# A change to a kernel

A Trainium2 kernel in raw Bass. Each change is traced through the code before it is run; then its result is given, and at the end why.

## The inputs

From the reference program:

~~~python
D_MODEL = 1024
BATCH = 1
SEQ = 1024
DEPTH = 1
DEC_BATCH = 8
DEC_SEQ = 1
PAST_LEN = 8192
PAGE_SIZE = 128
HGRN_HEADS = 8
HGRN_DK = 128
HGRN_F = HGRN_HEADS * HGRN_DK
HGRN_DV = D_MODEL // HGRN_HEADS
HGRN_V = HGRN_HEADS * HGRN_DV
HGRN_CHUNK = 64
LRU_WIDTH = D_MODEL
LRU_BLOCKS = 8
LRU_BW = LRU_WIDTH // LRU_BLOCKS
LRU_C = 8.0
CONV_W = 4
D_FF = 2816
EPS = 1e-6
IN_SPLITS = (HGRN_F, HGRN_F, HGRN_V, HGRN_V, LRU_WIDTH, LRU_WIDTH, D_MODEL, D_MODEL)
IN_WIDTH = HGRN_F * 2 + HGRN_V * 2 + LRU_WIDTH * 2 + D_MODEL * 2
kernel_name = "hgrn2_rglru_gated_macaron_step"
_drawn_inputs = setup_inputs
def setup_inputs(seed: int = 0) -> dict:
    key = jax.random.key(seed)
    ks = jax.random.split(key, 32)
    f32 = jnp.float32
    nrm = lambda k, shape, s: (jax.random.normal(k, shape, f32) * s)
    gain = lambda k, shape: 1.0 + 0.05 * jax.random.normal(k, shape, f32)
    u = jax.random.uniform(ks[20], (DEPTH, LRU_WIDTH), f32, 0.9, 0.999)
    sl = u ** (1.0 / LRU_C)
    lam = jnp.log(sl) - jnp.log1p(-sl)
    return {
        "x_prompt": nrm(ks[0], (BATCH, SEQ, D_MODEL), 1.0),
        "x_sample": nrm(ks[1], (DEC_BATCH, DEC_SEQ, D_MODEL), 1.0),
        "state_hgrn": nrm(ks[2], (DEPTH, DEC_BATCH, HGRN_HEADS, HGRN_DK, HGRN_DV), 0.5),
        "state_lru": nrm(ks[3], (DEPTH, DEC_BATCH, LRU_WIDTH), 0.5),
        "state_conv": nrm(ks[4], (DEPTH, DEC_BATCH, CONV_W - 1, LRU_WIDTH), 1.0),
        "ffn1_norm": gain(ks[5], (DEPTH, D_MODEL)),
        "ffn1_w_gate": nrm(ks[6], (DEPTH, D_MODEL, D_FF), D_MODEL ** -0.5),
        "ffn1_w_up": nrm(ks[7], (DEPTH, D_MODEL, D_FF), D_MODEL ** -0.5),
        "ffn1_w_down": nrm(ks[8], (DEPTH, D_FF, D_MODEL), D_FF ** -0.5),
        "mix_norm": gain(ks[9], (DEPTH, D_MODEL)),
        "w_in": nrm(ks[10], (DEPTH, D_MODEL, IN_WIDTH), D_MODEL ** -0.5),
        "hgrn_lower_bounds": nrm(ks[11], (DEPTH + 1, HGRN_F), 0.1),
        "hgrn_out_norm": gain(ks[12], (DEPTH, HGRN_V)),
        "conv_w": nrm(ks[13], (DEPTH, CONV_W, LRU_WIDTH), CONV_W ** -0.5),
        "conv_b": nrm(ks[14], (DEPTH, LRU_WIDTH), 0.01),
        "lru_w_a": nrm(ks[15], (DEPTH, LRU_BLOCKS, LRU_BW, LRU_BW), LRU_BW ** -0.5),
        "lru_b_a": nrm(ks[16], (DEPTH, LRU_WIDTH), 0.01),
        "lru_w_x": nrm(ks[17], (DEPTH, LRU_BLOCKS, LRU_BW, LRU_BW), LRU_BW ** -0.5),
        "lru_b_x": nrm(ks[18], (DEPTH, LRU_WIDTH), 0.01),
        "lru_lambda": lam,
        "w_a_up": nrm(ks[21], (DEPTH, HGRN_V, D_MODEL), HGRN_V ** -0.5),
        "w_b_up": nrm(ks[22], (DEPTH, LRU_WIDTH, D_MODEL), LRU_WIDTH ** -0.5),
        "w_out": nrm(ks[23], (DEPTH, D_MODEL, D_MODEL), D_MODEL ** -0.5),
        "ffn2_norm": gain(ks[24], (DEPTH, D_MODEL)),
        "ffn2_w_gate": nrm(ks[25], (DEPTH, D_MODEL, D_FF), D_MODEL ** -0.5),
        "ffn2_w_up": nrm(ks[26], (DEPTH, D_MODEL, D_FF), D_MODEL ** -0.5),
        "ffn2_w_down": nrm(ks[27], (DEPTH, D_FF, D_MODEL), D_FF ** -0.5),
        "final_norm": gain(ks[28], (D_MODEL,)),
    }
def setup_inputs(seed=0):
    import zlib
    import numpy as np
    out = dict(_drawn_inputs(seed))
    spreads = {}
    factors = {'hgrn_out_norm': 3.738, 'lru_b_a': 22.194, 'lru_b_x': 8.0, 'ffn2_norm': 3.013}
    for name, (base, spread) in spreads.items():
        noise = np.random.default_rng([zlib.crc32(name.encode()), seed]).standard_normal(out[name].shape)
        drawn = base * np.exp(spread * noise) if base else spread * noise
        out[name] = __import__('jax').numpy.asarray(drawn.astype(out[name].dtype))
    for name, factor in factors.items():
        out[name] = (out[name] * factor).astype(out[name].dtype)
    return out
~~~

## The kernel

This version passes the check below. Parts that the changes do not touch are left out, as marked.

~~~python
from contextlib import ExitStack
import concourse.bass as bass
from concourse import mybir
ALU = mybir.AluOpType
ACT = mybir.ActivationFunctionType
F32 = mybir.dt.float32
F32R = mybir.dt.float32r
BF16 = mybir.dt.bfloat16
U8 = mybir.dt.uint8
P = 128
D = 1024
KT = D // P
SEQ = 1024
DEC = 8
T = SEQ + DEC
NT = 3
TG = T // NT
# ... lines 18 to 47 left out
def tg(t):
    return slice(t * TG, (t + 1) * TG)
def wait(eng, sem, value):
    if not (isinstance(value, int) and value <= 0):
        eng.wait_ge(sem, value)
# ... lines 53 to 64 left out
def split_hi(act, k, slab, slot):
    act.wait_ge(k.slab_loaded[slab.buf], slab.pair * 16 + 16)
    act.activation(k.w_hi[slot][:, :], k.raw[slab.buf][:, :], ACT.Copy).then_inc(k.slab_hi, 1)
def split_lo(dve, k, slab, slot):
    dve.wait_ge(k.slab_hi, slab.done)
    dve.tensor_tensor(k.w_lo[slot][:, :], k.raw[slab.buf][:, :], k.w_hi[slot][:, :].bitcast(F32),
                      ALU.subtract).then_inc(k.slab_ready, 1)
# ... lines 72 to 83 left out
def norm_square(act, k, s, t, m):
    n = KT * t + m
    s.x_ready(act, t, m)
    if n >= 4:
        if (n - 4) % KT == KT - 1:
            act.wait_ge(s.mean_ready, (n - 4) // KT + 1)
        else:
            act.wait_ge(s.added, 6 * ((n - 4) // KT) + max((n - 4) % KT, 1))
    act.activation(s.square[n % 4][:, :], s.x[:, m, tg(t)], ACT.Square).then_inc(s.squared, 1)
def norm_rstd(act, k, s, t):
    act.wait_ge(s.mean_ready, t + 1)
    act.activation(s.rstd[:, tg(t)], k.bank[s.bank][:, 0:TG], ACT.Ln, bias=k.eps[:, 0:1]).then_inc(s.rstd_step, 1)
    act.wait_ge(s.rstd_step, 2 * t + 1)
    act.activation(s.rstd[:, tg(t)], s.rstd[:, tg(t)], ACT.Exp, scale=-0.5).then_inc(s.rstd_step, 1)
# ... lines 98 to 107 left out
def norm_add(eng, k, s, t, m):
    eng.wait_ge(s.squared, KT * t + m + 1)
    if m > 1:
        eng.wait_ge(s.added, 6 * t + m - 1)
    before = s.square[0] if m == 1 else s.sumsq[t % 2]
    eng.tensor_tensor(s.sumsq[t % 2][:, :], before[:, :], s.square[m % 4][:, :], ALU.add).then_inc(s.added, 1)
def norm_gpsimd(pool, k, s):
    for t in range(NT):
        wait(pool, s.mean_ready, t - 1)
        for m in range(1, KT - 1):
            norm_add(pool, k, s, t, m)
def norm_mean(pe, k, s, t):
    out = k.bank[s.bank][:, 0:TG]
    wait(pe, s.rstd_step, 2 * t - 1)
    pe.wait_ge(s.added, 6 * (t + 1))
    pe.matmul(out, k.ones_d[:, :], s.sumsq[t % 2][:, :], start=True, stop=False)
    pe.wait_ge(s.squared, KT * (t + 1))
    pe.matmul(out, k.ones_d[:, :], s.square[(KT - 1) % 4][:, :], start=False, stop=True).then_inc(s.mean_ready, 1)
def norm_apply(dve, k, s, t, m):
    if m == 0:
        dve.wait_ge(s.rstd_step, 2 * t + 2)
    dve.scalar_tensor_tensor(k.y[:, m, tg(t)], s.x[:, m, tg(t)], k.vec[:, s.gain, m:m + 1],
                             s.rstd[:, tg(t)], ALU.mult, ALU.mult).then_inc(s.h_ready, 1)
# ... lines 131 to 174 left out
def head_square_scalar(act, k, n1, n):
# ... lines 176 to 179 left out
    act.activation(n1.square[n % KT][:, :], n1.x[:, m, half(h)], ACT.Square).then_inc(n1.squared, 1)
# ... lines 181 to 185 left out
def head_mean(pe, k, n1, h):
    wait(pe, n1.rstd_step, 2 * h - 1)
    for n in range(KT * h, KT * h + KT):
        if n < KT and n % 2:
            pe.wait_ge(n1.squared_vector, n // 2 + 1)
        else:
            pe.wait_ge(n1.squared, n // 2 + 1 if n < KT else n - KT // 2 + 1)
# ... lines 193 to 203 left out
def block_part(part):
    return (slice(0, HW), slice(0, TG), slice(TG, HW))[part]
# ... lines 206 to 210 left out
    m, here, at = 2 * kappa + e, block_part(part), token_part(h, part)
# ... lines 212 to 218 left out
def head_high(act, k, s, j, kappa, part=ALL):
# ... lines 220 to 229 left out
    act.activation(s.blk_hi[j][:, kappa, here], src[:, kappa, here], ACT.Copy)\
        .then_inc(s.norm.early_hi if part == EARLY else s.norm.block_hi, 1)
def head_low(dve, k, s, j, kappa, part=ALL):
# ... lines 233 to 235 left out
    low = dve.tensor_tensor(s.blk_lo[j][:, kappa, here], src[:, kappa, here], s.blk_hi[j][:, kappa, here].bitcast(F32),
                            ALU.subtract)
# ... lines 238 to 246 left out
def head_tees(dve, k, s, kappa):
# ... lines 248 to 250 left out
    dve.tensor_tensor(t1[:, kappa, :], t3[:, kappa, :], t1[:, kappa, :], ALU.subtract).then_inc(n.tees, 1)
    dve.tensor_tensor(t3[:, kappa, :], t3[:, kappa, :], t2[:, kappa, :], ALU.subtract).then_inc(n.tees, 1)
    dve.wait_ge(n.tees, 4 * kappa + 2)
    dve.tensor_tensor(t2[:, kappa, :], t2[:, kappa, :], t1[:, kappa, :], ALU.subtract).then_inc(n.tees, 1)
    dve.wait_ge(n.tees, 4 * kappa + 3)
    dve.tensor_tensor(t4[:, kappa, :], t4[:, kappa, :], t2[:, kappa, :], ALU.subtract).then_inc(n.tees, 1)
def ffn_tensor(pe, k, s):
# ... lines 258 to 314 left out
    def down(i, last=False):
# ... lines 316 to 318 left out
        for t in range(NT):
            pe.wait_ge(s.hidden_lo, i * 4 + (3 if t == 0 else 4))
            for m in range(KT):
                n = 8 * t + m
                wait(pe, s.down_used, i * 24 + (n - 3))
                if first and n in (0, 2):
                    pe.wait_ge(s.silu if n == 0 else s.hidden, 4)
                for f in range(2):
                    done = three(pe, k.bank[DOWN_BANKS[n % 4]][:, 0:TG], ffn_weight(s, base + 2 * (m // 4) + f, m % 4),
                                 (s.hid_hi[:, f, tg(t)], s.hid_lo[:, f, tg(t)]), f == 0, f == 1)
# ... lines 329 to 345 left out
def unit_high(act, k, s, i, u):
# ... lines 347 to 371 left out
    act.activation(s.u_hi[u % 6][:, :], src, ACT.Copy).then_inc(s.unit_hi, 1)
def unit_low(dve, k, s, i, u):
# ... lines 374 to 389 left out
    dve.tensor_tensor(s.u_lo[u % 6][:, :], src, s.u_hi[u % 6][:, :].bitcast(F32), ALU.subtract).then_inc(s.unit_lo, 1)
def unit_sums(dve, k, s, i, n, places):
    s1, s3, s2, s4 = (t[:, :] for t in s.sum)
    (a11, a12), (a21, a22) = ([r[:, columns(b)] for b in range(2)] for r in k.raw)
    for place in places:
# ... lines 395 to 397 left out
        elif place == 1:
            slab_here(dve, k, s, i, 2 * n)
            out, a, b, op = s3, a21, a11, ALU.subtract
        elif place == 2:
            dve.wait_ge(s.sums, eights(i, 4 * n + 1))
            out, a, b, op = s2, s1, a11, ALU.subtract
        else:
            dve.wait_ge(s.sums, eights(i, 4 * n + 3))
            out, a, b, op = s4, a12, s2, ALU.subtract
# ... lines 407 to 411 left out
def hidden_high(act, k, s, i, n):
    f, h = hidden_part(i, n)
    act.wait_ge(s.hidden, i * 4 + (n + 1))
    act.activation(s.hid_hi[:, f, half(h)], s.gt[:, f, half(h)], ACT.Copy).then_inc(s.hidden_hi, 1)
def hidden_low(dve, k, s, i, n):
    f, h = hidden_part(i, n)
    dve.wait_ge(s.hidden_hi, i * 4 + (n + 1))
    dve.tensor_tensor(s.hid_lo[:, f, half(h)], s.gt[:, f, half(h)], s.hid_hi[:, f, half(h)].bitcast(F32),
                      ALU.subtract).then_inc(s.hidden_lo, 1)
def ffn_scalar(act, k, s):
# ... lines 422 to 451 left out
    def snap(i, up, n):
# ... lines 453 to 456 left out
        act.activation(halves(s.snap_t[n][:, :]), both(k, pair), ACT.Copy).then_inc(s.snap, 1)
# ... lines 458 to 506 left out
def ffn_vector(dve, k, s):
# ... lines 508 to 539 left out
        at = (0, 2, 1)[n]
# ... lines 541 to 556 left out
    def add(i, t, m):
        dve.wait_ge(s.down_ready, i * 24 + (8 * t + m + 1))
        dve.scalar_tensor_tensor(s.x[:, m, tg(t)], k.bank[DOWN_BANKS[(8 * t + m) % 4]][:, 0:TG], 0.5, s.x[:, m, tg(t)],
# ... lines 560 to 692 left out
def pair_high(act, k, s, j, c, p, first=False):
# ... lines 694 to 698 left out
    act.activation(s.u_hi[p][:, :], pair_source(k, s, p), ACT.Copy).then_inc(s.unit_hi, 1)
def pair_low(dve, k, s, j, c, p):
    dve.wait_ge(s.unit_hi, seven(j, c, p + 1))
    dve.tensor_tensor(s.u_lo[p][:, :], pair_source(k, s, p), s.u_hi[p][:, :].bitcast(F32), ALU.subtract)\
        .then_inc(s.unit_lo, 1)
def pair_sums(dve, k, s, j, c, places):
    s1, s3, s2, s4 = (t[:, :] for t in s.sum)
    (a11, a12), (a21, a22) = ([r[:, columns(b)] for b in range(2)] for r in k.raw)
    for place in places:
# ... lines 708 to 710 left out
        elif place == 1:
            row_slab(dve, k, j, c, 0)
            out, a, b, op = s3, a21, a11, ALU.subtract
        elif place == 2:
            dve.wait_ge(s.sums, four_of(j, c, 1))
            out, a, b, op = s2, s1, a11, ALU.subtract
        else:
            dve.wait_ge(s.sums, four_of(j, c, 3))
            out, a, b, op = s4, a12, s2, ALU.subtract
        dve.tensor_tensor(out, a, b, op).then_inc(s.sums, 1)
def snap(act, k, s, j, c, n):
    act.wait_ge(s.prod, seven(j, c, (1, 3, 4)[n]))
    act.activation(halves(s.snap_t[n][:, :]), both(k, (c, c, 1 - c)[n]), ACT.Copy).then_inc(s.snap, 1)
def mix(dve, k, s, j, c, n, to):
    at = (0, 2, 1)[n]
# ... lines 726 to 729 left out
def pair_tensor(pe, k, s, j, c, after, first=False):
# ... lines 731 to 762 left out
def plain_high(act, k, s, u):
    row = (u // 2) % 2
    row_slab(act, k, 0, u // 4, row)
    act.activation(s.u_hi[u][:, :], k.raw[row][:, columns(u % 2)], ACT.Copy).then_inc(s.unit_hi, 1)
def plain_low(dve, k, s, u):
    dve.wait_ge(s.unit_hi, u + 1)
    dve.tensor_tensor(s.u_lo[u][:, :], k.raw[(u // 2) % 2][:, columns(u % 2)], s.u_hi[u][:, :].bitcast(F32),
                      ALU.subtract).then_inc(s.unit_lo, 1)
# ... lines 771 to 826 left out
def plain_scalar(act, k, s):
    n = s.norm
    def read(n):
        tile, h = (0, 1, 3, 2, 0, 1, 2, 3)[n], n // 4
        to = (s.f, s.q, s.vb, s.sg)[tile]
        function = (ACT.Sigmoid, ACT.Silu, ACT.Copy, ACT.Silu)[tile]
# ... lines 833 to 864 left out
    for n in range(14):
        add(n)
        if n in (1, 2, 3, 4, 8, 9, 11, 12):
            plain_low(dve, k, s, (1, 2, 3, 4, 8, 9, 11, 12).index(n))
    for step in range(8):
        j, kappa = (B11, B21)[step // 4], step % 4
        head_fresh(dve, k, s, j, kappa, EARLY)
        if step < 5:
            add(14 + 2 * step)
        if kappa:
            head_low(dve, k, s, j, kappa - 1, EARLY)
        if step < 5:
            add(15 + 2 * step)
        if kappa == KAPPAS - 1:
            head_low(dve, k, s, j, kappa, EARLY)
def plain_vector(dve, k, s):
    def lows(j):
        for kappa in range(KAPPAS):
            head_low(dve, k, s, j, kappa)
    for j in (B11, B21):
        for kappa in range(KAPPAS + 1):
            if kappa < KAPPAS:
                head_fresh(dve, k, s, j, kappa, LATE)
            if kappa:
                head_low(dve, k, s, j, kappa - 1, LATE)
    for kappa in range(KAPPAS + 1):
        if kappa < KAPPAS:
            for j in (B12, B22):
                head_fresh(dve, k, s, j, kappa)
        if kappa:
            for j in (B12, B22):
                head_low(dve, k, s, j, kappa - 1)
    dve.wait_ge(k.reset_ready, 2)
    dve.wait_ge(k.consts_loaded, 16)
    dve.tensor_copy(k.mask[:, :], k.consts[:, 3, :]).then_inc(s.zeroed, 1)
    for n in range(2):
        dve.memset(s.sc[n][:, :], 0.0).then_inc(s.zeroed, 1)
    for kappa in range(KAPPAS):
        head_tees(dve, k, s, kappa)
    affine(dve, k, s, 0, first=True)
    pair_sums(dve, k, s, 1, 0, range(4))
    for p in (0, 1):
        pair_low(dve, k, s, 1, 0, p)
    cumulate(dve, k, s, 0)
    lows(T2)
    keys(dve, k, s, 0)
    lows(T3)
    queries(dve, k, s, 0, first=True)
    for p in (2, 3):
        pair_low(dve, k, s, 1, 0, p)
    lows(T1)
def log_decay(act, k, s, j):
    act.wait_ge(s.f_ready, j * 1 + 1)
    act.activation(s.b[:, :], s.f[:, 0:SEQ], ACT.Ln).then_inc(s.logf, 1)
def exp_decay(act, k, s, j):
    act.wait_ge(s.cum, j * 1 + 1)
    act.activation(s.ke[:, 0:SEQ], s.b[:, :], ACT.Exp, scale=-1.0).then_inc(s.exp_minus, 1)
    act.activation(s.b[:, :], s.b[:, :], ACT.Exp).then_inc(s.exp_plus, 1)
def affine(dve, k, s, j, first=False):
    if first:
        dve.wait_ge(s.first_used, 5)
    else:
        dve.wait_ge(s.shaped, j * 5 - 3)
    dve.tensor_scalar(s.f[:, :], s.f[:, :], k.par[:, 1, bass.ds(j, 1)], k.par[:, 0, bass.ds(j, 1)],
                      ALU.mult, ALU.add).then_inc(s.f_ready, 1)
def cumulate(dve, k, s, j):
    dve.wait_ge(s.f_ready, j * 1 + 1)
    dve.tensor_copy(s.el[:, 16:24], s.f[:, SEQ:T]).then_inc(s.el_ready, 1)
    dve.wait_ge(s.logf, j * 1 + 1)
    dve.tensor_tensor_scan(s.b[:, :], k.reset[:, :], s.b[:, :], 0.0, ALU.mult, ALU.add).then_inc(s.cum, 1)
def keys(dve, k, s, j):
# ... lines 936 to 941 stand in the diff
def queries(dve, k, s, j, first=False):
    dve.wait_ge(s.exp_plus, j * 1 + 1)
    dve.tensor_copy(s.el[:, 0:16], s.b[:, CHUNK - 1:SEQ:CHUNK]).then_inc(s.el_ready, 1)
    if first:
        dve.wait_ge(s.first_used, 6)
    else:
        dve.wait_ge(s.shaped, j * 5 - 2)
        dve.wait_ge(s.taken, one_of(j, 0))
        dve.wait_ge(s.gated, j * 1)
    dve.tensor_copy(s.qe[:, SEQ:T], s.q[:, SEQ:T]).then_inc(s.qe_s, 1)
    dve.wait_ge(s.el_ready, j * 2 + 2)
    dve.wait_ge(s.qe_s, j * 1 + 1)
    dve.tensor_tensor(s.qe[:, 0:SEQ], s.q[:, 0:SEQ], s.b[:, :], ALU.mult).then_inc(s.qe_ready, 1)
def core_tensor(pe, k, s, h, n):
    def chunk_keys(n):
        tok = slice(n * P, (n + 1) * P)
        wait(pe, s.kt_used, h * 9 + n)
        pe.transpose(k.bank[4][:, 0:P], s.ke[:, tok], k.ident[:, :]).then_inc(s.kt_ready, 1)
        wait(pe, s.sc_used, h * 8 + n)
        pe.matmul(k.bank[5][:, 0:P], s.ke[:, tok], s.qe[:, tok], start=True, stop=True).then_inc(s.sc_ready, 1)
    def updates(n):
        pe.wait_ge(s.kt_used, h * 9 + (n + 1))
        wait(pe, s.u_used, h * 16 + 2 * n)
        for c in range(2):
            pe.matmul(k.bank[6][:, c * P:(c + 1) * P], s.kt[n % 2][:, c, :], s.v[:, n, :], start=True, stop=True)\
                .then_inc(s.u_ready, 1)
    def output(n):
        pe.wait_ge(s.state, h * 17 + (2 * n + 2))
        pe.wait_ge(s.sc_used, h * 8 + (n + 1))
        wait(pe, s.o_used, h * 9 + n)
        o = k.bank[7]
        for c in range(2):
            cols = slice(n * P + c * CHUNK, n * P + (c + 1) * CHUNK)
            pe.matmul(o[:, c * CHUNK:(c + 1) * CHUNK], s.s[(2 * n + c) % 4][:, :], s.qe[:, cols],
                      start=c == 0, stop=False, skip_group_check=True)
        pe.matmul(o[:, 0:P], s.v[:, n, :], s.sc[n % 2][:, :], start=False, stop=True, skip_group_check=True)\
            .then_inc(s.o_ready, 1)
    if n == 1:
        pe.wait_ge(s.v_ready, h * 3 + 3)
    if 1 <= n < 9:
        updates(n - 1)
    if 2 <= n < 10:
        output(n - 2)
    if n == 0:
        pe.wait_ge(s.ke_ready, h * 1 + 1)
        pe.wait_ge(s.qe_ready, h * 1 + 1)
        pe.wait_ge(s.v_ready, h * 3 + 1)
    if n < 8:
        chunk_keys(n)
    if n == 8:
        pe.wait_ge(s.kt_used, h * 9 + 8)
        pe.transpose(k.bank[4][0:DEC, 0:P], s.ke[:, SEQ:T], k.ident[:, :]).then_inc(s.kt_ready, 1)
    if n in (9, 10):
        q = n - 9
        pe.wait_ge(s.kt_used, h * 9 + 9)
        pe.wait_ge(s.vm_ready, h * 2 + (q + 1))
        pe.wait_ge(s.u_used, h * 16 + 16)
        pe.wait_ge(s.sc_used, h * 8 + 8)
        pe.matmul(k.bank[6 - q][:, 0:4 * P], s.kt[0][0:DEC, 0, :], s.vm[0:DEC, :, :], start=True, stop=True)\
            .then_inc(s.u_ready, 1)
    if n == 11:
        pe.wait_ge(s.ss_new, h * 8 + 8)
        pe.wait_ge(s.o_used, h * 9 + 8)
        for b in range(DEC):
            last = pe.matmul(k.bank[7][:, b:b + 1], s.ss[:, b, :], s.qe[:, SEQ + b:SEQ + b + 1], start=True, stop=True)
# ... lines 1007 to 1017 stand in the diff
    else:
        pe.wait_ge(s.taken, one_of(j, -1))
        pe.wait_ge(s.mixed, three_of(j, -1, 1))
        pe.wait_ge(s.ln, j * 3 - 3)
    pe.transpose(k.bank[5][0:DEC, 0:P], s.vb[:, SEQ:T], k.ident[:, :]).then_inc(s.vt_ready, 1)
    for n in range(TILES):
        last = pe.transpose(k.bank[6 + n // 4][:, (n % 4) * P:(n % 4 + 1) * P], s.vb[:, n * P:(n + 1) * P],
                            k.ident[:, :])
        if n % 4 == 3:
            last.then_inc(s.vt_ready, 1)
def core_scalar(act, k, s, h, n):
    if 1 <= n < 9:
        m = n - 1
        act.wait_ge(s.u_ready, h * 18 + (2 * m + 2))
        for c in range(2):
            if m >= 2:
                act.wait_ge(s.state, h * 17 + (2 * m - 1))
            act.activation(s.ue[m % 2][:, c, :], k.bank[6][:, c * P:(c + 1) * P], ACT.Identity,
                           scale=s.el[:, 2 * m + c:2 * m + c + 1]).then_inc(s.u_used, 1)
    if n < 9:
        act.wait_ge(s.kt_ready, h * 9 + (n + 1))
        if n >= 2:
            act.wait_ge(s.u_ready, h * 18 + 2 * (n - 1))
        if n < 8:
            act.activation(s.kt[n % 2][0:CHUNK, 0, :], k.bank[4][0:CHUNK, 0:P], ACT.Copy)
            act.activation(s.kt[n % 2][CHUNK:P, 1, :], k.bank[4][CHUNK:P, 0:P], ACT.Copy).then_inc(s.kt_used, 1)
        else:
            act.activation(s.kt[0][0:DEC, 0, :], k.bank[4][0:DEC, 0:P], ACT.Copy).then_inc(s.kt_used, 1)
def core_turned(act, k, s, h):
    for n in range(3):
        act.wait_ge(s.vt_ready, h * 3 + (n + 1))
        first, tiles, rows = ((TILES, 1, DEC), (0, 4, P), (4, 4, P))[n]
        act.activation(s.v[0:rows, first:first + tiles, :].rearrange("p a d -> p (a d)"),
                       k.bank[5 + n][0:rows, 0:tiles * P], ACT.Copy).then_inc(s.v_ready, 1)
def core_vector(dve, k, s, h, n):
# ... lines 1053 to 1058 left out
    if 1 <= n < 9:
        for c in (2 * (n - 1), 2 * (n - 1) + 1):
            dve.wait_ge(s.u_used, h * 16 + (c + 1))
            dve.wait_ge(s.state, h * 17 + (c + 1))
            dve.scalar_tensor_tensor(s.s[(c + 1) % 4][:, :], s.s[c % 4][:, :], s.el[:, c:c + 1],
                                     s.ue[(n - 1) % 2][:, c % 2, :], ALU.mult, ALU.add).then_inc(s.state, 1)
    if n < 8:
        wait_apart(dve, s.sc_ready, h * 8 + (n + 1), s.dve_passed)
        dve.copy_predicated(s.sc[n % 2][:, :], k.mask[:, :], k.bank[5][:, 0:P]).then_inc(s.sc_used, 1)
    if n in (8, 9):
        q = n - 8
        if q:
            dve.wait_ge(s.u_ready, h * 18 + 17)
        dve.tensor_tensor(s.vm[0:DEC, :, :], s.v[0:DEC, 8:9, :].to_broadcast((DEC, 4, P)),
                          k.ident[0:DEC, 4 * q:4 * q + 4].unsqueeze(2).to_broadcast((DEC, 4, P)),
                          ALU.mult).then_inc(s.vm_ready, 1)
    if n in (9, 10):
        q = n - 9
        dve.wait_ge(s.u_ready, h * 18 + (17 + q))
        dve.wait_ge(s.ss_loaded, h * 16 + 16)
        for b in range(4 * q, 4 * q + 4):
            dve.scalar_tensor_tensor(s.ss[:, b, :], s.ss[:, b, :], s.el[:, 16 + b:17 + b],
                                     k.bank[6 - q][:, (b % 4) * P:(b % 4 + 1) * P],
                                     ALU.mult, ALU.add).then_inc(s.ss_new, 1)
    if n == 11:
        dve.wait_ge(s.o_ready, h * 9 + 9)
        dve.tensor_copy(s.qe[:, SEQ:T], k.bank[7][:, 0:DEC]).then_inc(s.o_used, 1)
        wait(dve, s.pstate_stored, h * 16)
        dve.wait_ge(s.state, h * 17 + 17)
        dve.tensor_copy(s.s_out[:, :], s.s[0][:, :]).then_inc(s.pstate_ready, 1)
def finish_square(act, k, s, h):
    act.wait_ge(s.o_used, h * 9 + 9)
# ... lines 1091 to 1096 stand in the diff
        act.activation(s.sq[:, tg(t)], k.bank[MEAN_BANKS[t]][:, 0:TG], ACT.Ln, bias=k.eps[:, 0:1]).then_inc(s.ln, 1)
def finish_rstd(act, k, s, h):
    act.wait_ge(s.ln, h * 3 + 3)
    act.activation(s.sq[:, :], s.sq[:, :], ACT.Exp, scale=-0.5).then_inc(s.rstd, 1)
def finish_vector(dve, k, s, h, first=False):
    o = s.qe[:, :]
    dve.wait_ge(s.rstd, h * 1 + 1)
    dve.scalar_tensor_tensor(o, o, k.vec[:, GO, bass.ds(h, 1)], s.sq[:, :], ALU.mult, ALU.mult).then_inc(s.scaled, 1)
    dve.wait_ge(s.scaled, h * 1 + 1)
    if first:
        dve.wait_ge(s.first_used, 8)
    else:
        dve.wait_ge(s.shaped, h * 5)
    dve.tensor_tensor(s.sq[:, :], o, s.sg[:, :], ALU.mult).then_inc(s.gated, 1)
def store_states(sp, k, s, h):
    sp.wait_ge(s.ss_new, h * 8 + 8)
    sp.wait_ge(s.o_ready, h * 9 + 9)
    sp.dma_start(k.hgrn_s[bass.ds(h, 1)].rearrange("a p c -> p (a c)"),
                 s.ss[:, :, :].rearrange("p b d -> p (b d)")).then_inc(s.ss_stored, 16)
    sp.wait_ge(s.pstate_ready, h * 1 + 1)
    sp.dma_start(k.hgrn_p[bass.ds(h, 1)].rearrange("a p c -> p (a c)"), s.s_out[:, :]).then_inc(s.pstate_stored, 16)
def load_states(sp, k, s, h):
    wait(sp, s.ss_stored, h * 16)
    sp.dma_start(s.ss[:, :, :].rearrange("p b d -> p (b d)"),
                 k.state_hgrn[bass.ds(h, 1)].rearrange("a p c -> p (a c)")).then_inc(s.ss_loaded, 16)
def store_out(sp, k, s, h):
    sp.wait_ge(s.gated, h * 1 + 1)
    sp.dma_start(k.oa_dram[bass.ds(h, 1)].rearrange("a p t -> p (a t)"), s.sq[:, :]).then_inc(s.o_stored, 16)
def store_gates(sp, k, s, j):
    sp.wait_ge(s.gate_shaped, j * 3 - 21)
    sp.wait_ge(s.taken, one_of(j, 0))
    sp.dma_start(k.sg_dram[bass.ds(j * 2 - 16, 2)].rearrange("a p t -> p a t"), s.sgt[:, :, :])\
# ... lines 1129 to 1132 left out
def lru_tensor(pe, k, s, b, t):
# ... lines 1134 to 1136 left out
    wait(pe, s.gates_used, b * 6 + (2 if t == 2 else 0))
    for c in range(2):
        pe.matmul(k.bank[4 + 2 * c + t % 2][:, 0:TG], s.lw[:, c, :], s.xc[:, tg(t)],
                  start=True, stop=True).then_inc(s.gates_ready, 1)
def lru_gpsimd(pool, k, s):
    def block(b):
        wait(pool, s.gates_ready, b * 6)
# ... lines 1144 to 1149 left out
def lru_gates(act, k, s, b, t):
    for c, (dst, bias) in enumerate(((s.rb, BA), (s.ib, BX))):
        wait_apart(act, s.gates_ready, b * 6 + (2 * t + c + 1), s.act_passed)
        act.activation(dst[:, tg(t)], k.bank[4 + 2 * c + t % 2][:, 0:TG], ACT.Sigmoid,
# ... lines 1154 to 1157 left out
def lru_power(act, k, s, b):
# ... lines 1159 to 1163 left out
    wait(act, s.z_stored, b * 16)
# ... lines 1165 to 1168 left out
def lru_conv(dve, k, s, j, rounds):
# ... lines 1170 to 1174 left out
    for n in rounds:
        if n == 0:
            dve.wait_ge(s.mixed, three_of(j, 0, 0))
            wait(dve, s.gated_in, b * 1)
# ... lines 1179 to 1204 left out
    dve.tensor_tensor(s.ib[:, :], s.ib[:, :], s.tb[:, :], ALU.mult).then_inc(s.driven, 1)
    dve.wait_ge(s.driven, b * 1 + 1)
    dve.tensor_tensor_scan(s.tb[:, 0:SEQ], s.rb[:, 0:SEQ], s.ib[:, 0:SEQ], 0.0, ALU.mult, ALU.add).then_inc(s.states, 1)
    dve.tensor_tensor(s.tb[:, SEQ:T], s.rb[:, SEQ:T], k.h0[:, one, :].rearrange("p a b -> p (a b)"), ALU.mult)\
        .then_inc(s.states, 1)
    dve.wait_ge(s.states, b * 5 + 2)
    dve.tensor_tensor(s.tb[:, SEQ:T], s.tb[:, SEQ:T], s.ib[:, SEQ:T], ALU.add).then_inc(s.states, 1)
    dve.wait_ge(s.states, b * 5 + 3)
    dve.tensor_copy(k.lru_out[:, one, 0:1].rearrange("p a b -> p (a b)"), s.tb[:, SEQ - 1:SEQ]).then_inc(s.states, 1)
    dve.tensor_copy(k.lru_out[:, one, 1:9].rearrange("p a b -> p (a b)"), s.tb[:, SEQ:T]).then_inc(s.states, 1)
    dve.wait_ge(s.gelued, b * 1 + 1)
    dve.wait_ge(s.taken, one_of(j, -1))
    dve.tensor_tensor(s.z[:, :], s.tb[:, :], s.yb[:, :], ALU.mult).then_inc(s.ob_ready, 1)
HGRN, LAST_HGRN, LRU = range(3)
def groups(engine, body):
    body(1, HGRN, True)
    with engine.Fori(2, HEADS) as j:
        body(j, HGRN)
    body(HEADS, LAST_HGRN)
    body(HEADS + 1, LRU)
    with engine.Fori(HEADS + 2, GROUPS - 1) as j:
        body(j, LRU)
    body(GROUPS - 1, LRU, True)
def mid_tensor(pe, k, s):
    def group(j, kind, edge=False):
        first = kind == HGRN and edge
        def beside_core(half):
            if half == 0:
                core_turn(pe, k, s, j, first)
            elif half <= 12:
                core_tensor(pe, k, s, j - 1, half - 1)
        def beside_lru(half):
# ... lines 1237 to 1243 stand in the diff
        else:
            pair_tensor(pe, k, s, j, 0, beside_lru)
        pair_tensor(pe, k, s, j, 1, beside_finish)
        if kind == LAST_HGRN:
            pe.wait_ge(s.ln, 3 * HEADS)
    plain_tensor(pe, k, s)
    groups(pe, group)
def mid_scalar(act, k, s):
    def ahead(j, c, ps, edge=False):
        if not edge:
            for p in ps:
                pair_high(act, k, s, j, c, p)
    def shape(j, c, n, to, function, done):
        act.wait_ge(s.mixed, three_of(j, c, n + 1))
        act.activation(to, to, function).then_inc(done, 1)
    def take(j, c, to, function):
        act.wait_ge(s.prod, seven(j, c, 7))
        act.activation(halves(to), both(k, c), function).then_inc(s.taken, 1)
    def core_pair(j, kind, first):
        h = j - 1
        pair_high(act, k, s, j, 0, 6, first)
        core_turned(act, k, s, h)
        if first:
            act.wait_ge(s.zeroed, 5)
        for hf in range(1, 14):
            n = hf - 1
            if hf in (1, 5, 7):
                snap(act, k, s, j, 0, (1, 5, 7).index(hf))
            if n < 9:
                core_scalar(act, k, s, h, n)
            p = {2: 0, 3: 1, 8: 2, 9: 3, 11: 4, 12: 5}.get(hf)
# ... lines 1275 to 1284 left out
        if kind == HGRN:
            shape(j, 0, 0, s.q[:, half(0)], ACT.Silu, s.shaped)
            wait(act, s.qe_ready, j * 1)
# ... lines 1288 to 1311 left out
    def head_pair(j):
# ... lines 1313 to 1329 left out
        take(j, 1, s.vb[:, half(1)], ACT.Copy)
    def recurrent_pair(j, kind, edge):
# ... lines 1332 to 1347 left out
        snap(act, k, s, j, 1, 2)
        if edge:
            ups_high(act, k, s, 1)
            for m in range(2):
                oa_high(act, k, s, m)
        ahead(j + 1, 0, (3, 4, 5), edge)
        if kind == LRU:
            act.wait_ge(s.ob_ready, j - 8)
        take(j, 1, s.yb[:, half(1)], ACT.Gelu_apprx_tanh)
        act.wait_ge(s.mixed, three_of(j, 1, 1))
        act.activation(s.yb[:, half(0)], s.snap_t[0][:, :], ACT.Gelu_apprx_tanh).then_inc(s.gelued, 1)
    def group(j, kind, edge=False):
        if kind == LRU:
            lru_pair(j)
        else:
            core_pair(j, kind, kind == HGRN and edge)
        if kind == HGRN:
            head_pair(j)
        else:
            recurrent_pair(j, kind, kind == LRU and edge)
    plain_scalar(act, k, s)
    groups(act, group)
def mid_vector(dve, k, s):
    def ahead(j, c, ps, edge=False):
        if not edge:
            for p in ps:
                pair_low(dve, k, s, j, c, p)
    def sums(j, c, places, edge=False):
        if not edge:
            pair_sums(dve, k, s, j, c, places)
    def core_pair(j, kind, first):
# ... lines 1379 to 1384 stand in the diff
        else:
            pair_low(dve, k, s, j, 0, 6)
        to = ((s.q[:, half(0)], s.f[:, half(1)], s.f[:, half(0)]) if kind == HGRN else
              (s.sgt[:, 0, half(0)], s.sgt[:, 1, half(1)], s.sgt[:, 1, half(0)]))
        for hf in range(1, 13):
            core_vector(dve, k, s, h, hf - 1)
            if first:
                for p in {1: (4, 5), 2: (6,)}.get(hf, ()):
                    pair_low(dve, k, s, 1, 0, p)
                if 3 <= hf < 7:
                    head_low(dve, k, s, T4, hf - 3)
            if hf in (3, 9, 11):
                n = (3, 9, 11).index(hf)
                dve.wait_ge(s.ke_ready if n else s.qe_ready, j * 1)
                if n == 1 and kind == LAST_HGRN:
                    dve.wait_ge(s.vt_ready, 3 * HEADS)
                mix(dve, k, s, j, 0, n, to[n])
            if hf in (4, 5, 6, 7):
                sums(j, 1, (hf - 4,))
            p = {2: 0, 3: 1, 8: 2, 9: 3, 11: 4, 12: 5}.get(hf)
            if p is not None:
                pair_low(dve, k, s, j, 1, p)
    def lru_pair(j):
        b = j - 9
        pair_low(dve, k, s, j, 0, 6)
        lru_conv(dve, k, s, j, (0, 1, 2))
        dve.wait_ge(s.sg_stored, j * 16 - 128)
        mix(dve, k, s, j, 0, 0, s.sgt[:, 0, half(0)])
        lru_conv(dve, k, s, j, (3,))
        ahead(j, 1, (0, 1))
        sums(j, 1, range(4))
        mix(dve, k, s, j, 0, 1, s.sgt[:, 1, half(1)])
        ahead(j, 1, (2, 3))
        lru_gated(dve, k, s, b)
        mix(dve, k, s, j, 0, 2, s.sgt[:, 1, half(0)])
        ahead(j, 1, (4, 5))
    def head_pair(j, first):
# ... lines 1422 to 1427 stand in the diff
        mix(dve, k, s, j, 1, 0, s.vb[:, half(0)])
        ahead(j + 1, 0, (0,))
        keys(dve, k, s, j)
        ahead(j + 1, 0, (1,))
        finish_vector(dve, k, s, h, first)
        queries(dve, k, s, j)
        ahead(j + 1, 0, (2,))
        dve.wait_ge(s.gated, j * 1)
        mix(dve, k, s, j, 1, 1, s.sg[:, half(1)])
        ahead(j + 1, 0, (3,))
        ahead(j + 1, 0, (4,))
        mix(dve, k, s, j, 1, 2, s.sg[:, half(0)])
        ahead(j + 1, 0, (5,))
    def recurrent_pair(j, kind, edge):
        pair_low(dve, k, s, j, 1, 6)
# ... lines 1443 to 1448 stand in the diff
        mix(dve, k, s, j, 1, 0, s.snap_t[0][:, :])
        ahead(j + 1, 0, (0, 1), edge)
        if kind == LAST_HGRN:
            finish_vector(dve, k, s, j - 1)
            dve.wait_ge(s.zeroed, 6)
        else:
            lru_tail(dve, k, s, j)
        if edge:
            ups_low(dve, k, s, 0)
        ahead(j + 1, 0, (2,), edge)
        if kind == LRU:
            dve.wait_ge(s.conv, j * 8 - 64)
        mix(dve, k, s, j, 1, 1, s.xr[:, 3 + HW:3 + T])
        if edge:
            ups_low(dve, k, s, 1)
        ahead(j + 1, 0, (3, 4), edge)
        mix(dve, k, s, j, 1, 2, s.xr[:, 3:3 + HW])
        ahead(j + 1, 0, (5,), edge)
    def group(j, kind, edge=False):
        first = kind == HGRN and edge
        if kind == LRU:
            lru_pair(j)
        else:
            core_pair(j, kind, first)
        if kind == HGRN:
            head_pair(j, first)
        else:
            recurrent_pair(j, kind, kind == LRU and edge)
    plain_vector(dve, k, s)
    groups(dve, group)
def mid_sync(sp, k, s):
    for row in range(2):
# ... lines 1481 to 1495 left out
    def group(j, kind, edge=False):
        last = kind == LRU and edge
# ... lines 1498 to 1505 left out
        if kind != LRU:
# ... lines 1507 to 1511 left out
        if kind != LRU:
# ... lines 1513 to 1520 left out
        if kind == LRU and not last:
# ... lines 1522 to 1540 left out
def oa_high(act, k, s, m):
    act.wait_ge(s.oa_loaded[m // 2], 32)
    act.activation(k.h_hi[:, m, :], k.h_f[:, m, :], ACT.Copy).then_inc(s.oa_hi, 1)
def oa_low(dve, k, s, m):
    dve.wait_ge(s.oa_hi, m + 1)
    dve.tensor_tensor(k.h_lo[:, m, :], k.h_f[:, m, :], k.h_hi[:, m, :].bitcast(F32), ALU.subtract).then_inc(s.oa_lo, 1)
def ob_high(act, k, s, m):
    act.wait_ge(s.ob_loaded[m // 2], 32)
    act.activation(s.ob_hi[m // 2][:, m % 2, :], s.ob_f[m // 2][:, m % 2, :], ACT.Copy).then_inc(s.ob_hi_done, 1)
def ob_low(dve, k, s, m):
    dve.wait_ge(s.ob_hi_done, m + 1)
    dve.tensor_tensor(s.ob_lo[m // 2][:, m % 2, :], s.ob_f[m // 2][:, m % 2, :],
                      s.ob_hi[m // 2][:, m % 2, :].bitcast(F32), ALU.subtract).then_inc(s.ob_lo_done, 1)
def ups_tensor(pe, k, s):
    for c in range(KT):
        pe.wait_ge(k.slab_ready, c + 1)
        if c == 0:
            for b in range(4):
                pe.wait_ge(s.oa_lo, 2 * b + 2)
                for t in range(NT):
# ... lines 1561 to 1564 left out
                    last = product(pe, k, k.bank[t][:, 0:TG], 0, k.h_hi, k.h_lo, tg(t), range(2 * b, 2 * b + 2))
# ... lines 1566 to 1568 left out
        for t in range(NT):
            pe.wait_ge(s.up_used, 3 * c + t - 2)
            product(pe, k, k.bank[t][:, 0:TG], c % 4, k.h_hi, k.h_lo, tg(t)).then_inc(s.up_ready, 1)
            if c == 2:
                lru_tensor(pe, k, s, KT - 1, t)
    for c in range(KT):
        pe.wait_ge(k.slab_ready, KT + c + 1)
        for t in range(NT):
            pe.wait_ge(s.up_used, 3 * (KT + c) + t - 2)
            for m in range(KT):
                if c == 0 and t == 0 and m % 2 == 0:
                    pe.wait_ge(s.ob_lo_done, m + 2)
                x = (s.ob_hi[m // 2][:, m % 2, tg(t)], s.ob_lo[m // 2][:, m % 2, tg(t)])
                last = three(pe, k.bank[t][:, 0:TG], weight(k, c % 4, m), x, m == 0, m == KT - 1)
# ... lines 1583 to 1606 left out
def ups_vector(dve, k, s):
# ... lines 1608 to 1612 left out
    for u in range(UPS):
        m = u % KT
        for t in range(NT):
            dve.wait_ge(s.up_ready, 3 * u + t + 1)
            dve.wait_ge(s.sg_loaded[u % 2], 16 * (u // 2) + 16)
            if u >= KT:
                wait(dve, s.m_ready, 3 * m + t)
            dve.tensor_tensor(s.mtb[:, :] if u >= KT else k.m[:, m, tg(t)], s.sgs[u % 2][:, tg(t)], k.bank[t][:, 0:TG], ALU.mult)\
                .then_inc(s.up_used, 1)
            if u >= KT:
                dve.wait_ge(s.up_used, 3 * u + t + 1)
                dve.tensor_tensor(k.m[:, m, tg(t)], k.m[:, m, tg(t)], s.mtb[:, :], ALU.add).then_inc(s.m_ready, 1)
# ... lines 1625 to 1694 left out
def m_part(m, t):
    return (slice(None), m, slice(None) if t is None else tg(t)), m + (t or 0) + 1
def m_high(act, k, s, m, t=None):
    at, count = m_part(m, t)
    act.wait_ge(s.up_ready, 3 * KT)
    act.wait_ge(s.m_ready, 3 * m + (3 if t is None else t + 1))
    act.activation(k.h_hi[at], k.m[at], ACT.Copy).then_inc(s.m_hi, 1)
def m_low(dve, k, s, m, t=None):
    at, count = m_part(m, t)
    dve.wait_ge(s.m_hi, count)
    dve.tensor_tensor(k.h_lo[at], k.m[at], k.h_hi[at].bitcast(F32), ALU.subtract).then_inc(s.m_lo, 1)
# ... lines 1706 to 1740 left out
def out_vector(dve, k, s):
    f2 = s.ffn
    def add(n):
        c, t = out_unit(n)
        dve.wait_ge(s.unit_ready, n + 1)
        dve.tensor_tensor(k.x[:, c, tg(t)], k.x[:, c, tg(t)], k.bank[n % 3][:, 0:TG], ALU.add).then_inc(s.unit_used, 1)
# ... lines 1747 to 1776 left out
def out_tensor(pe, k, s):
    for n in range(OUT_UNITS):
# ... lines 1779 to 1782 left out
        wait(pe, s.unit_used, n - 2)
        product(pe, k, k.bank[n % 3][:, 0:TG], c % 4, k.h_hi, k.h_lo, tg(t)).then_inc(s.unit_ready, 1)
# ... lines 1785 to 1790 left out
def params_vector(dve, k, s, part):
# ... lines 1792 to 1798 left out
    if part == 0:
# ... lines 1800 to 1802 left out
        then(dve.tensor_tensor(e0, l0, mx, ALU.subtract))
        then(dve.tensor_tensor(e1, l1, mx, ALU.subtract))
# ... lines 1805 to 1824 left out
def build(nc, x_t, w_slabs, lru_w, vec, state_hgrn, state_lru, state_conv, consts,
# ... lines 1826 to 1833 left out
    class Region:
        def __init__(self, start, end):
            self.at, self.end = start, end
        def put(self, name, shape, dtype):
            size = {F32: 4, F32R: 4, BF16: 2, U8: 1}[dtype]
            for n in shape[1:]:
                size *= n
            t = nc.alloc_sbuf_tensor_at(name, list(shape), dtype, offset=self.at)
            self.at += (size + 31) // 32 * 32
            assert self.at <= self.end, (name, self.at, self.end)
            return t
# ... lines 1845 to 1851 left out
    k.ident, k.ones_d, k.ones_h = (k.consts[:, n, :] for n in range(3))
# ... lines 1853 to 1863 left out
    second = acts.end
# ... lines 1865 to 1876 left out
    end = 229344
    def blocks(prefix, regions):
        hi, lo, f = [None] * 8, [None] * 8, [None] * 8
        for region, names in regions:
            for name in names:
# ... lines 1882 to 1884 left out
                if to is lo:
                    f[j] = Region(at, end).put(f"{prefix}_blk_f{j}", [P, KAPPAS, HW], F32)
# ... lines 1887 to 1897 left out
    def hidden_tiles(prefix, region):
        hid_hi = region.put(f"{prefix}_hid_hi", [P, 2, T], F32R)
        at = region.at
        return dict(hid_hi=hid_hi, hid_lo=region.put(f"{prefix}_hid_lo", [P, 2, T], F32R),
                    gt=Region(at, end).put(f"{prefix}_gt", [P, 2, T], F32))
    def sums(prefix, region):
        return [region.put(f"{prefix}_sum{n}", [P, 4 * P], F32) for n in range(4)]
    def norm_tiles(prefix, region, rstd=True):
        fields = dict(rstd=region.put(f"{prefix}_rstd", [P, T], F32)) if rstd else {}
        fields["square"] = [region.put(f"{prefix}_square{n}", [P, TG], F32) for n in range(4)]
        fields["sumsq"] = [region.put(f"{prefix}_sumsq{n}", [P, TG], F32) for n in range(2)]
        return fields
    r = Region(hidden, ring.at)
    n1_all = Region(hidden, end).put("n1_squares", [P, KT, HW], F32)
# ... lines 1912 to 1914 left out
    r = Region(slots, end)
# ... lines 1916 to 1920 left out
    k.ffn1["sum"] = sums("f1", Region(r.at, end))
    k.ffn1["snap_t"] = [Region(r.at + 8192 + 2080 * n, end).put(f"f1_snap{n}", [P, HW], F32) for n in range(3)]
    k.ffn1.update(blk_hi=k.ffn1["blk_hi"][:7] + [r.put("f1_blk_hi7", [P, KAPPAS, HW], F32R)],
                  blk_lo=k.ffn1["blk_lo"][:7] + [r.put("f1_blk_lo7", [P, KAPPAS, HW], F32R)])
    r, late = Region(hidden, ring.at), Region(slots, end)
    k.ffn2 = ring_slots("f2", Region(198400, end), late)
    k.ffn2["sum"] = sums("f2", Region(late.at, end))
    snaps = [Region(late.at + 8192 + 2080 * n, end).put(f"f2_snap{n}", [P, HW], F32) for n in range(2)]
    k.ffn2.update(blocks("f2", ((Region(8704, second), "hi2 lo2 hi3 lo3 hi6 lo6 hi4 hi5".split()),
                                (r, "hi0 lo0 lo4 lo5".split()), (late, "hi7 lo7 hi1 lo1".split()))))
    assert late.at <= 198400
    r = Region(198400 + 8192, end)
    n2_tiles = norm_tiles("n2", Region(r.at, end), rstd=False)
    k.ffn2.update(hidden_tiles("f2", r))
    n2_tiles["rstd"] = r.put("n2_rstd", [P, T], F32)
    k.ffn2["snap_t"] = snaps + [r.put("f2_snap2", [P, HW], F32)]
    n3_tiles = norm_tiles("n3", Region(181888, 198400))
    w1, w2 = hidden + 2 * KAPPAS * HW * 4, slots + 7 * 4096 + 3 * 2080 + 8192
    k.mid = blocks("mix", ((Region(8704, 8704 + ACTS), "hi2 hi3 hi4 hi5".split()),
                           (Region(8704 + ACTS, second), "lo2 lo3 lo4 lo5".split()),
                           (Region(second, hidden), "hi0 lo0 hi1 lo1".split()),
                           (Region(hidden, ring.at), "hi6 lo6 hi7 lo7".split())))
    r = Region(slots, w2)
    k.mid.update(u_hi=[], u_lo=[])
    places = [(r, n) for n in range(7)] + [(Region(w2 + 7 * 4128 + 32, end), 7)]
    for region, n in places:
        k.mid.u_hi.append(region.put(f"mix_u_hi{n}", [P, 4 * P], F32R))
        k.mid.u_lo.append(region.put(f"mix_u_lo{n}", [P, 4 * P], F32R))
    nm_tiles = norm_tiles("nm", Region(r.at, w2))
    k.mid.snap_t = [r.put(f"mix_snap{n}", [P, HW], F32) for n in range(3)]
    k.mid.sum = sums("mix", r)
    r = Region(w2, end)
    k.mid.f = r.put("f", [P, T], F32)
    xr = r.at
    k.mid.b = r.put("b", [P, SEQ], F32)
    r.at = xr + 4160
    gates_at = r.at
# ... lines 1958 to 1965 stand in the diff
    k.mid.el = r.put("el", [P, 24], F32)
    k.mid.ue = [r.put(f"ue{n}", [P, 2, P], F32) for n in range(2)]
    r = Region(w1, ring.at)
    k.mid.v = r.put("v", [P, TILES + 1, P], F32)
    k.mid.ss = r.put("ss", [P, DEC, P], F32)
    k.mid.vm = r.put("vm", [P, 4, P], F32)
# ... lines 1972 to 1977 stand in the diff
    k.mid.yb = Region(w2, xr).put("yb", [P, T], F32)
    for name in ("xc", "rb", "tb", "z", "ib"):
        k.mid[name] = r.put(name, [P, T], F32)
    r = Region(w1, ring.at)
    k.mid.lru_w = r.put("lru_w", [P, 2, KT, P], F32)
    k.mid.lw = r.put("lw", [P, 2, P], F32)
    r = Region(slots + 8 * 4096, w2)
    k.mid.sgs = [r.put(f"sgs{n}", [P, T], F32) for n in range(2)]
    k.mid.mtb = r.put("mtb", [P, TG], F32)
    k.mid.update(ob_hi=[], ob_lo=[], ob_f=[])
    for b in range(4):
        at = hidden + 16512 * b if b < 2 else w2 + 16512 * (b - 2)
        k.mid.ob_hi.append(Region(at, end).put(f"ob_hi{b}", [P, 2, T], F32R))
        k.mid.ob_lo.append(Region(at + 8256, end).put(f"ob_lo{b}", [P, 2, T], F32R))
        k.mid.ob_f.append(Region(at + 8256, end).put(f"ob_f{b}", [P, 2, T], F32))
    with ExitStack() as ctx:
        k.pair = [ctx.enter_context(nc.psum_tensor(f"banks{n}", [P, 2, 512], F32)) for n in range(4)]
        k.bank = [k.pair[n // 2][:, n % 2, :] for n in range(8)]
        def sem(name):
            return ctx.enter_context(nc.semaphore(name))
        def stage(prefix, names, **fields):
            s = Names(**fields)
            for name in names.split():
                s[name] = sem(f"{prefix}_{name}")
            return s
        k.slab_loaded = [sem("slab_loaded0"), sem("slab_loaded1")]
        for name in ("slab_hi", "slab_ready", "x_spilled", "vec_loaded", "consts_loaded", "lru_w_loaded",
                     "states_loaded", "reset_ready", "par_ready", "stored"):
            k[name] = sem(name)
        x_loaded = [sem(f"x_loaded{n}") for n in range(KT)]
        MEAN = "squared added mean_ready rstd_step"
        HEAD = "fresh block_hi block_lo tees"
# ... lines 2010 to 2012 left out
        n1 = stage("n1", "squared squared_vector added rstd_step " + HEAD, gain=G1, x=k.x1, x_loaded=x_loaded,
# ... lines 2014 to 2016 left out
        w = stage("w", "unit_hi unit_lo sums prod snap mixed taken shaped gate_shaped gelued first_used "
                  "kt_ready kt_used sc_ready sc_used u_ready u_used state o_ready o_used ss_new ss_loaded ss_stored "
                  "pstate_ready pstate_stored vm_ready squared mean_ready ln rstd scaled gated o_stored f_ready logf "
# ... lines 2020 to 2022 left out
                  norm=nm, gate_up_done=f1.prod, down_used=f1.down_used, ffn_unit_lo=f1.unit_lo, **k.mid)
# ... lines 2024 to 2053 left out
        def _(sp):
# ... lines 2055 to 2070 left out
            for t, m, n in pieces:
                sp.wait_ge(n3.h_ready, t * KT + n)
                sp.dma_start(y_out[:, m:n, tg(t)], k.y[:, m:n, tg(t)]).then_inc(k.stored, 16)
# ... lines 2074 to 2181 left out
~~~

## The check

Each version is built for the chip and then run in the instruction-level simulator with its race detector on. The run must end, and the outputs must be finite and agree with the reference within bounds. A version can fail by a data race, a semaphore race, a deadlock, NaN or inf, wrong values, a read of memory that it has not written, or a refusal by the build. The simulator fills memory that was never written with NaN and refuses most reads of bytes that still belong to an earlier tile.

## Change 1, to the kernel above

~~~diff
--- before.py
+++ after.py
@@ -936,6 +936,7 @@
     dve.wait_ge(s.el_ready, j * 2 + 1)
     dve.tensor_scalar(s.f[:, :], s.f[:, :], -1.0, 1.0, ALU.mult, ALU.add).then_inc(s.key, 1)
     dve.wait_ge(s.key, j * 1 + 1)
+    wait(dve, s.mean_ready, j * 3)
     dve.tensor_copy(s.ke[:, SEQ:T], s.f[:, SEQ:T])
     dve.wait_ge(s.exp_minus, j * 1 + 1)
     dve.tensor_tensor(s.ke[:, 0:SEQ], s.ke[:, 0:SEQ], s.f[:, 0:SEQ], ALU.mult).then_inc(s.ke_ready, 1)
@@ -1007,11 +1008,12 @@
         last.then_inc(s.o_ready, 1)
 MEAN_BANKS = (4, 5, 7)
 def core_means(pe, k, s, h):
-    pe.wait_ge(s.squared, h * 1 + 1)
+    pe.wait_ge(s.squared, h * 3 + 3)
     pe.wait_ge(s.kt_used, h * 9 + 9)
     for t in range(NT):
-        pe.matmul(k.bank[MEAN_BANKS[t]][:, 0:TG], k.ones_h[:, :], s.sq[:, tg(t)], start=True, stop=True)\
-            .then_inc(s.mean_ready, 1)
+        out = k.bank[MEAN_BANKS[t]][:, 0:TG]
+        pe.matmul(out, k.ones_hr[:, :], s.sq_hi[:, tg(t)], start=True, stop=False)
+        pe.matmul(out, k.ones_hr[:, :], s.sq_lo[:, tg(t)], start=False, stop=True).then_inc(s.mean_ready, 1)
 def core_turn(pe, k, s, j, first=False):
     if first:
         pe.wait_ge(s.first_used, 8)
@@ -1091,6 +1093,11 @@
     wait(act, s.scaled, h * 1)
     wait(act, s.o_stored, h * 16)
     act.activation(s.sq[:, :], s.qe[:, :], ACT.Square).then_inc(s.squared, 1)
+    act.wait_ge(s.squared, h * 3 + 1)
+    act.activation(s.sq_hi[:, :], s.sq[:, :], ACT.Copy).then_inc(s.squared, 1)
+def finish_low(dve, k, s, h):
+    dve.wait_ge(s.squared, h * 3 + 2)
+    dve.tensor_tensor(s.sq_lo[:, :], s.sq[:, :], s.sq_hi[:, :].bitcast(F32), ALU.subtract).then_inc(s.squared, 1)
 def finish_log(act, k, s, h):
     for t in range(NT):
         act.wait_ge(s.mean_ready, h * 3 + (t + 1))
@@ -1237,7 +1244,7 @@
             if half in (5, 7, 9):
                 lru_tensor(pe, k, s, j - 9, (half - 5) // 2)
         def beside_finish(half):
-            if half == 1 and kind != LRU:
+            if half == 3 and kind != LRU:
                 core_means(pe, k, s, j - 1)
         if kind == LAST_HGRN or kind == HGRN:
             pair_tensor(pe, k, s, j, 0, beside_core, first)
@@ -1379,6 +1386,7 @@
         h = j - 1
         if first:
             dve.wait_ge(s.prod, PLAIN)
+            dve.tensor_copy(k.ones_hr[:, :], k.ones_h)
             for n in range(2):
                 dve.memset(s.kt[n][:, :, :], 0.0).then_inc(s.zeroed, 1)
             dve.wait_ge(s.zeroed, 5)
@@ -1422,6 +1430,7 @@
         h = j - 1
         affine(dve, k, s, j)
         pair_low(dve, k, s, j, 1, 6)
+        finish_low(dve, k, s, h)
         sums(j + 1, 0, range(4))
         cumulate(dve, k, s, j)
         dve.wait_ge(s.vt_ready, j * 3)
@@ -1443,6 +1452,7 @@
         if kind == LAST_HGRN:
             dve.wait_ge(s.qe_ready, HEADS)
             dve.memset(s.xr[:, 0:3], 0.0).then_inc(s.zeroed, 1)
+            finish_low(dve, k, s, j - 1)
         sums(j + 1, 0, range(4), edge)
         if kind == LRU:
             lru_mult2(dve, k, s, j - 9)
@@ -1958,8 +1968,10 @@
     k.mid.q = r.put("q", [P, T], F32)
     k.mid.vb = r.put("vb", [P, T], F32)
     k.mid.sg = r.put("sg", [P, T], F32)
+    k.mid.sq_hi = Region(r.at, end).put("sq_hi", [P, T], F32R)
     k.mid.ke = r.put("ke", [P, T], F32)
     k.mid.qe = r.put("qe", [P, T], F32)
+    k.mid.sq_lo = Region(r.at, end).put("sq_lo", [P, T], F32R)
     k.mid.sq = r.put("sq", [P, T], F32)
     ninth = r.at
     k.mid.sc = [r.put(f"sc{n}", [P, P], F32) for n in range(2)]
@@ -1972,6 +1984,7 @@
     k.mid.s = [r.put(f"s{n}", [P, P], F32) for n in range(4)]
     k.mid.s_out = r.put("s_out", [P, P], F32)
     k.mid.kt = [r.put(f"kt{n}", [P, 2, P], F32) for n in range(2)]
+    k.ones_hr = r.put("ones_hr", [P, P], F32R)
     k.mid.sgt = Region(gates_at, end).put("sgt", [P, 2, T], F32)
     k.mid.xr = Region(xr, gates_at).put("xr", [P, T + 3], F32)
     r = Region(gates_at + 2 * 4128, end)
~~~

### Trace

1. Hunks in order.
 - `keys`: a DVE wait on `mean_ready` >= 3j before the copy into `ke[:, SEQ:T]`.
 - `core_means`: PE waits `squared` >= 3h+3; two F32R matmuls per t into banks 4, 5, 7, from `sq_hi` and `sq_lo`.
 - `finish_square`: an ACT copy `sq` to `sq_hi`. `finish_low`: DVE writes `sq_lo`. `squared` now rises 3 per head.
 - `beside_finish`: half 1 becomes half 3.
 - `core_pair`, first: DVE copies `ones_h` to `ones_hr`.
 - `head_pair` and `recurrent_pair` (LAST_HGRN): calls of `finish_low`.
 - Layout: `sq_hi` on the bytes of `ke`, `sq_lo` on those of `sq`, `ones_hr` after `kt`.

2. Layout in bytes. `f` takes 4128 at w2, so `xr` = w2+4128 and `gates_at` = w2+8288. Then `q` +0, `vb` +4128, `sg` +8256, `ke` +12384, `qe` +16512, `sq` +20640 from `gates_at`. `Region(r.at, end)` is a separate region, so `r.at` does not advance and no later offset moves. `sq_hi` equals `ke` and `sq_lo` equals `sq`, each 4128 bytes.

3. Does `ones_hr` fit? From w1: `v` 4608, `ss` 4096, `vm` 2048, `s` 2048, `s_out` 512, `kt` 2048, totalling 15360; with 512 more, 15872. The region also holds `hi6 lo6 hi7 lo7` from `hidden`, 4 × 8256 = 33024, and w1 is `hidden` + 16512, so at least 16512 bytes are there. It fits.

4. Who else owns bytes 15360 to 15872 from w1? They fall in `lo7`, kappa 3 (lo7 offset 7104 to 7616). `kt` occupies lo7 offsets 5056 to 7104, also reaching kappa 3, and is memset after `dve.wait_ge(s.prod, PLAIN)`; the new copy stands after that same wait, which orders it behind the plain products' reads. Afterwards `lru_w` and `lw` reach only w1+9216, and `ob_hi[1]` belongs to a later stage. Nothing printed overwrites the ones before the last mean.

5. Is `ones_hr` visible to PE? The copy carries no increment. The first PE read waits `squared` >= 3, whose third increment is `finish_low` on DVE, many instructions later; the DVE queue is strict FIFO, and DVE has meanwhile waited `zeroed` >= 5 for memsets issued behind the copy. The source was waited for by `dve.wait_ge(k.consts_loaded, 16)`. The value is a mean weight over 128 rows, presumably 1/128, a power of two that rounding keeps.

6. Counts of `squared`. Head 0: ACT square gives 1, ACT waits 1, ACT copy gives 2, DVE waits 2 and gives 3, PE waits 3. Head 3: start 9, then 10, 11, 12. Head 7: 21, then 22, 23, 24. Could a different increment meet a wait? Each step waits for the one before; and head h+1's square follows head h's `finish_log` on ACT, which waited `mean_ready` 3h+3, itself after PE's 3h+3. The chain is total, so no two increments compete.

7. Is `ke` dead when ACT writes `sq_hi`? `finish_square` waits `o_used` >= 9h+9. That increment follows DVE's `o_ready` 9h+9, issued by PE after the chunk transposes, the score matmuls and the `ke[:, SEQ:T]` transpose. The Trainium skill states that matmuls start and complete in program order, so all reads of `ke` are over.

8. Is `sq_hi` dead when the next head's keys arrive? For j=1, `keys` now waits `mean_ready` >= 3, which head 0's three means give; j=7 waits 21; j=0 skips the wait. That covers `ke[:, SEQ:T]`. The other writer is ACT, `act.activation(s.ke[:, 0:SEQ], ..., ACT.Exp, scale=-1.0)` in `exp_decay`, which has no `mean_ready` wait of its own. It is safe if `finish_log(h)` comes before it on ACT. The order in `head_pair` of the scalar engine is in lines 1313 to 1329, left out. Putting both Ln steps before both Exp steps would save table loads, which agrees with that order but does not prove it. This stays the main open place.

9. `sq` and `sq_lo` in place. `finish_low` reads `sq` and writes the same index; its wait for 3h+2 also means the ACT copy has finished reading `sq`. Then `finish_log` writes `sq[:, tg(t)]` after `mean_ready` 3h+t+1, which sits on the second matmul of that t; slices are 344 columns and disjoint. Later means read other slices. The next square waits `scaled` and `o_stored` as before.

10. Operand legality. Both matmul operands are F32R; each is produced by an instruction writing an F32R tile (DVE copy, ACT Copy, DVE subtract), the same form as `split_hi` and `split_lo`. The output is 344 fp32 columns, under 512. `start=True, stop=False` then `start=False, stop=True` is one group per bank, and the banks are distinct.

11. Banks at half 3. Bank 4 is drained by `kt_used` 9h+9, bank 5 by `ss_new` 8h+8 (waited at n=11), bank 7 by `o_used` behind `squared`. The second pair uses `both(k, 1)` and its partner, banks 0 to 3. The next `core_turn` waits `ln` j*3-3, except on the first, so the later position does not collide.

12. Could half 3 deadlock? PE needs `finish_low`, which stands behind `affine` and `pair_low(j, 1, 6)`; those need ACT shapes and unit 6, plus already finished mixes of pair 0. The square itself previously had to be reachable with PE stopped at half 1. The risk is an ACT or DVE step needed by PE halves 1 to 3 but queued behind `finish_log`; snap 0 needs only product 1. Those lines are left out, and no printed line closes a cycle. For LAST_HGRN, `finish_low` follows a wait on `qe_ready` 8 and a memset, both satisfied by earlier heads.

13. LRU reuse. `rb` lies on `ke`, that is on `sq_hi`. ACT writes it in group 9, after `finish_log(7)` on its own queue; PE also waits `ln` 24 at the end of group 8. This closes.

14. Values. hi plus rounded lo keeps nearly fp32 accuracy, so the mean stays well within bounds.

15. Weighing. No fault is certain in the printed lines. The riskiest new access is `sq_hi` over `ke`: the read before it is closed by `act.wait_ge(s.o_used, h * 9 + 9)`, the DVE write after it by `wait(dve, s.mean_ready, j * 3)`. The ACT exponential rests on unseen order, with a data race or a hang at the moved half as the residual risks. The forecast is a pass.

Verdict before the run: it passes the check (chance of passing: 77 in 100).

### Result

The version passed the check. It also gave the right result on a Trainium2 chip.

## Why change 1 passed

A near version failed with a data race:

~~~text
RaceCondition: Single-core race (core 0)
WRITE(ones_hr_264) without proper synchronization with prior op WRITE(mix_blk_lo7_207) which is DVE instruction #833, but this WRITE is only synchronized with DVE instructions through #830.
Prior Instruction I-4026 : DVE TensorTensor wait:S[nm_block_hi]>=15 out=[dt.float32r@mix_blk_lo7_207_set+1548:[[2064, 128], [1, 516]]] in=[dt.float32@mix_blk_f3_192_set+1548:[[2064, 128], [1, 516]], dt.float32@mix_blk_hi7_206_set+1548:[[2064, 128], [1, 516]]] op=AluOpType.subtract  update:S[nm_block_lo]++1
[cut]
~~~

From that version to this one:

~~~diff
--- before.py
+++ after.py
@@ -897,5 +897,4 @@
     dve.wait_ge(k.reset_ready, 2)
     dve.wait_ge(k.consts_loaded, 16)
-    dve.tensor_copy(k.ones_hr[:, :], k.ones_h)
     dve.tensor_copy(k.mask[:, :], k.consts[:, 3, :]).then_inc(s.zeroed, 1)
     for n in range(2):
@@ -1388,4 +1387,5 @@
         if first:
             dve.wait_ge(s.prod, PLAIN)
+            dve.tensor_copy(k.ones_hr[:, :], k.ones_h)
             for n in range(2):
                 dve.memset(s.kt[n][:, :, :], 0.0).then_inc(s.zeroed, 1)
~~~

`ones_hr` was the easiest place to break. It begins 15360 bytes past w1, and w1 is `hidden` + 16512, so it covers bytes 7104 to 7616 of `lo7`. These lie in kappa 3 of that block, which begins at 6192.

The near version made the copy in `plain_vector`, directly after the waits on `reset_ready` and `consts_loaded`; neither of these orders it behind the last writes of the blocks. Its message names the pair: the write of `ones_hr` against DVE #833, the subtract into `mix_blk_lo7` at element 1548 = 3 × 516, with DVE ordered only through #830. Being earlier on the same queue did not count. The Trainium skill likewise says that the DVE's drain is no data-visibility fence.

The passing version copies after `dve.wait_ge(s.prod, PLAIN)`. The tensor engine reaches that count by products that consume the blocks, so the wait puts the copy behind the writes of `lo7` as well as behind their reads. The tensor engine's own block waits are left out; the pass is consistent with them. `kt` stands on the neighbouring bytes and was already protected by the same wait.

The other overlays hold too: `o_used` guards `ke` before `sq_hi`, and `mean_ready` guards the later copy into `ke[:, SEQ:T]`.

The trace in hindsight. The forecast was right. Step 4 decided it: it put `ones_hr` in `lo7` at 7104 to 7616 and named the wait on `prod`. It spoke only of the products' reads; the near run shows that the earlier DVE write needs ordering too, and the pass is consistent with the same wait giving it. Step 4 names `ob_hi[1]` as the later user, while the tile that reaches these bytes is `ob_lo[1]` with `ob_f[1]`, from w1+8256.

Step 5 guessed the value 1/128. Steps 6, 8 and 13 rested on the left-out place of `finish_log`, and step 12 on left-out lines. The result settles the open `exp_decay` order and the feared hang at half 3: neither failed in the simulator, and the chip's result was right.

To carry over. When a new constant is placed over bytes of an earlier block, compute which part it covers and require that its first write be ordered behind that part's last write and reads, as the wait on `prod` does here, even when the earlier write was on the same Vector queue.
